# A change to a kernel

A Trainium2 kernel in raw Bass. Each change is traced through the code before it is run; then its result is given, and at the end why.

## The inputs

From the reference program:

~~~python
D_MODEL = 1024
BATCH = 1
SEQ = 256
DEPTH = 1
GDN_HEADS = 8
GDN_DK = 128
GDN_DV = 128
GDN_CONV = 4
GDN_CHUNK = 64
NSA_HEADS = 8
NSA_GROUPS = 2
NSA_DH = 128
CMP_BLOCK = 32
CMP_STRIDE = 16
CMP_HIDDEN = 256
SEL_BLOCK = 64
SEL_TOPN = 16
WINDOW = 512
NSA_Q_BLOCK = 32
FORCE_BONUS = 1000.0
REL_BUCKETS = 32
REL_MAX_DIST = 1024
FFN_HIDDEN = ((8 * D_MODEL + 3 * 256 - 1) // (3 * 256)) * 256
NORM_EPS = 1e-6
GDN_QK_W = GDN_HEADS * GDN_DK
GDN_V_W = GDN_HEADS * GDN_DV
NSA_W = NSA_HEADS * NSA_DH
NSA_KV_W = NSA_GROUPS * NSA_DH
IN_SPLITS = (GDN_QK_W, GDN_QK_W, GDN_V_W, GDN_V_W, GDN_HEADS, GDN_HEADS,
             NSA_W, 6 * NSA_KV_W, 3 * NSA_HEADS, 2 * D_MODEL)
IN_WIDTH = sum(IN_SPLITS)
kernel_name = "hybrid_gdn_nsa_gated_merge_swiglu"
_drawn_inputs = setup_inputs
def setup_inputs(seed: int = 0) -> dict:
    key = jax.random.key(seed)
    ks = jax.random.split(key, 21)
    L = DEPTH
    f32 = jnp.float32
    def nrm(k, shape, scale):
        return jax.random.normal(k, shape, f32) * scale
    dt = jnp.exp(jax.random.uniform(ks[5], (L, GDN_HEADS), f32, math.log(1e-3), math.log(1e-1)))
    return {
        "x": nrm(ks[0], (BATCH, SEQ, D_MODEL), 1.0),
        "norm1_w": 1.0 + nrm(ks[1], (L, D_MODEL), 0.02),
        "w_in": nrm(ks[2], (L, D_MODEL, IN_WIDTH), D_MODEL ** -0.5),
        "conv_w": nrm(ks[3], (L, GDN_CONV, 2 * GDN_QK_W + GDN_V_W), GDN_CONV ** -0.5),
        "a_log": jnp.log(jax.random.uniform(ks[4], (L, GDN_HEADS), f32, 1.0, 16.0)),
        "dt_bias": dt + jnp.log(-jnp.expm1(-dt)),
        "gdn_norm_w": 1.0 + nrm(ks[6], (L, GDN_DV), 0.02),
        "cmp_pe": nrm(ks[7], (L, 2, CMP_BLOCK, NSA_DH), 0.02),
        "cmp_w1": nrm(ks[8], (L, 2, CMP_BLOCK * NSA_DH, CMP_HIDDEN), (CMP_BLOCK * NSA_DH) ** -0.5),
        "cmp_w2": nrm(ks[9], (L, 2, CMP_HIDDEN, NSA_DH), CMP_HIDDEN ** -0.5),
        "q_norm_w": 1.0 + nrm(ks[10], (L, NSA_DH), 0.02),
        "k_norm_w": 1.0 + nrm(ks[11], (L, 3, NSA_DH), 0.02),
        "rel_bias": nrm(ks[12], (REL_BUCKETS, NSA_HEADS), 0.5),
        "w_proj_a": nrm(ks[13], (L, GDN_V_W, D_MODEL), GDN_V_W ** -0.5),
        "w_proj_b": nrm(ks[14], (L, NSA_W, D_MODEL), NSA_W ** -0.5),
        "w_out": nrm(ks[15], (L, D_MODEL, D_MODEL), D_MODEL ** -0.5),
        "norm2_w": 1.0 + nrm(ks[16], (L, D_MODEL), 0.02),
        "w_gate": nrm(ks[17], (L, D_MODEL, FFN_HIDDEN), D_MODEL ** -0.5),
        "w_up": nrm(ks[18], (L, D_MODEL, FFN_HIDDEN), D_MODEL ** -0.5),
        "w_down": nrm(ks[19], (L, FFN_HIDDEN, D_MODEL), FFN_HIDDEN ** -0.5),
    }
def setup_inputs(seed=0):
    import zlib
    import numpy as np
    out = dict(_drawn_inputs(seed))
    spreads = {}
    factors = {'norm1_w': 4.28,
     'gdn_norm_w': 8.0,
     'cmp_pe': 43.521,
     'q_norm_w': 8.0,
     'k_norm_w': 8.0,
     'norm2_w': 13.517,
     'rel_bias': 4.98}
    for name, (base, spread) in spreads.items():
        noise = np.random.default_rng([zlib.crc32(name.encode()), seed]).standard_normal(out[name].shape)
        drawn = base * np.exp(spread * noise) if base else spread * noise
        out[name] = jnp.asarray(drawn.astype(out[name].dtype))
    for name, factor in factors.items():
        out[name] = (out[name] * factor).astype(out[name].dtype)
    return out
~~~

## The kernel

This version passes the check below. Parts that the changes do not touch are left out, as marked.

~~~python
import math
from contextlib import ExitStack
import concourse.bass as bass
import numpy as np
from concourse import mybir
D_MODEL, SEQ = 1024, 256
HEADS, DH = 8, 128
GROUPS = 2
CMP_BLOCK, CMP_STRIDE, CMP_HIDDEN = 32, 16, 256
NCMP = SEQ // CMP_STRIDE - CMP_BLOCK // CMP_STRIDE + 1
CONV = 4
REL_BUCKETS, REL_MAX_DIST = 32, 1024
FFN = ((8 * D_MODEL + 3 * 256 - 1) // (3 * 256)) * 256
EPS = 1e-6
P = 128
TT = SEQ // P
KT = D_MODEL // P
CW = 256
LEVELS = int(math.log2(P))
# ... lines 20 to 28 left out
ROW_N1, ROW_N2, ROW_GDN, ROW_QN, ROW_KN, ROW_PE = 0, KT, 2 * KT, 2 * KT + 1, 2 * KT + 2, 2 * KT + 5
NROWS = ROW_PE + 2 * CMP_BLOCK
# ... lines 31 to 37 stand in the diff
    out += [("wo", i) for i in range(4)]
    nf = FFN // P
# ... lines 40 to 45 left out
CHUNKS = weight_chunks()
AT = {k: n for n, k in enumerate(CHUNKS)}
# ... lines 48 to 58 left out
SPLIT = [n for n, (k, _) in enumerate(CHUNKS) if k not in UNSPLIT]
SPLIT_NO = {n: s for s, n in enumerate(SPLIT)}
LAST_OF_KIND = (("pb", 3),)
# ... lines 62 to 69 stand in the diff
NB = 4
GRING = 3
def stage_use(name, b):
# ... lines 73 to 101 stand in the diff
                 c_ident, c_upper, c_negmask, c_levels, c_onehot, c_rowvalid, bias_rows, sub_a, sub_d, sub_dt, out):
    f32, f32r, i32, u8 = mybir.dt.float32, mybir.dt.float32r, mybir.dt.int32, mybir.dt.uint8
    ALU, ACT, AX = mybir.AluOpType, mybir.ActivationFunctionType, mybir.AxisListType
    ctx = ExitStack()
    with ctx:
        KB = 1024
        base = 16512
        cursor = [base]
        def at(name, addr, shape, dt=f32):
            return nc.alloc_sbuf_tensor_at(name, shape, dt, offset=addr)
# ... lines 112 to 118 left out
        NRAW, NSPL = 3, 2
# ... lines 120 to 136 left out
        kT, qT, vT, kn, ET, AXb, ATb, Db, DTb = (ar(i, n) for i, n in enumerate(
# ... lines 138 to 154 left out
        g_hi = [ar(8, f"g_hi{i}", (P, SEQ), f32r, off=i * KB) for i in range(4)]
        g_lo = [ar(8, f"g_lo{i}", (P, SEQ), f32r, off=(4 + i) * KB) for i in range(4)]
        out_sb = ar(1, "out_sb", (P, TT, D_MODEL))
# ... lines 158 to 164 stand in the diff
        sub_t = at("sub_t", z_at + 6 * KB, [P, SUB * SUB])
        sub_tt = at("sub_tt", z_at + 7 * KB, [P, SUB * SUB])
# ... lines 167 to 169 left out
        vs, vw = own("vs", [P, TT, GROUPS, DH]), own("vw", [P, TT, GROUPS, DH])
        sc_at = take(4 * KB)
        sc = [at(f"sc{i}", sc_at + i * 2 * KB, [P, 2, SEQ]) for i in range(2)]
        sub_x = at("sub_x", sc_at + 2 * KB, [P, 512])
# ... lines 174 to 179 stand in the diff
        rows_b = at("rows_b", sc_at + 512, [NROWS, P])
        wsm = at("wsm", sc_at + KB, [P, KT, NSMALL])
        wsm_hi = at("wsm_hi", pt_at, [P, KT, NSMALL], f32r)
# ... lines 183 to 187 left out
        vc = at("vc", cursor[0] - KB, [P, DH])
# ... lines 189 to 200 left out
        col = {n: own("c_" + n, [P, HEADS, TT]) for n in (
# ... lines 202 to 215 left out
        def sem(name):
            return ctx.enter_context(nc.semaphore(name))
# ... lines 218 to 223 left out
        x_in, vec_in, ident_in, const_in, levels_in, small_in, misc_in = sem("x_in"), sem("vec_in"), sem("ident_in"), sem("const_in"), sem("levels_in"), sem("small_in"), sem("misc_in")
# ... lines 225 to 227 left out
        ones_set, relb_set, d_init = sem("ones_set"), sem("relb_set"), sem("d_init")
        dve_step, act_step = sem("dve_step"), sem("act_step")
        pre_pe, pre_dve, pre_act = sem("pre_pe"), sem("pre_dve"), sem("pre_act")
        xss, xn_done = sem("xss"), sem("xn_done")
        tr_ready, h_hi_done, h_lo_done = sem("tr_ready"), sem("h_hi_done"), sem("h_lo_done")
        conv_acc, conv_done, conv_sq, colsum = (sem(n) for n in ("conv_acc", "conv_done", "conv_sq", "colsum"))
        cols_ready, rk_ready, rq_ready, rn_ready = sem("cols_ready"), sem("rk_ready"), sem("rq_ready"), sem("rn_ready")
        g_mm = sem("g_mm")
        g_out = [sem(f"g_out{i}") for i in range(GRING)]
        et_ready, kf_ready, ss_ready, on_ready = (sem(n) for n in (
            "et_ready", "kf_ready", "ss_ready", "on_ready"))
# ... lines 239 to 244 stand in the diff
        flat_done = sem("flat_done")
        m_pe, m_out = sem("m_pe"), sem("m_out")
        hid_raw, hid_mm, hid_th, hid_done, pc_s, pc_e = (sem(n) for n in ("hid_raw", "hid_mm", "hid_th", "hid_done", "pc_s", "pc_e"))
        l_mm, s_done, e_done, p_done, t_mm, t_out, v_mm, v_out = (sem(n) for n in (
            "l_mm", "s_done", "e_done", "p_done", "t_mm", "t_out", "v_mm", "v_out"))
        ya_hi_done, ya_lo_done, yb_hi_done, yb_lo_done = (sem(n) for n in ("ya_hi_done", "ya_lo_done", "yb_hi_done", "yb_lo_done"))
        mg_done, pa_done, pb_read, mix_done, mix_hi_done, mix_lo_done = (sem(n) for n in (
            "mg_done", "pa_done", "pb_read", "mix_done", "mix_hi_done", "mix_lo_done"))
        gside, uside = sem("gside"), sem("uside")
        x1_rstd, rows_mm, rows_out, dn_last = sem("x1_rstd"), sem("rows_mm"), sem("rows_out"), sem("dn_last")
        x1_done, gsum_done, usum_done, sg_done, gu_done, g_hi_done, g_lo_done, fin = (sem(n) for n in (
# ... lines 256 to 302 left out
        def wait_use(eng, name, b):
            u = stage_use(name, b)
# ... lines 305 to 310 stand in the diff
            return col[name][:, 2 * b:2 * b + 2, :].rearrange("p h t -> p (h t)")
        def wide_col(name, b):
            return pcol(name, b).unsqueeze(2).to_broadcast([P, 4, P])
        block = ctx.enter_context(nc.Block())
        @block.sync
        def _(sp):
            sp.dma_start(x_sb[:], x[0].rearrange("(t p) d -> p t d", p=P)).then_inc(x_in, 16)
            sp.dma_start(ident[:], c_ident).then_inc(ident_in, 16)
            def load_chunk(n):
# ... lines 320 to 326 left out
                for where, src in chunk_source(n):
                    r = raw[n % NRAW]
                    dst = r[:, :, where] if where is not None else r[:].rearrange("p k c -> p (k c)").rearrange("p (k c) -> p k c", k=2)
# ... lines 330 to 348 left out
        def _(pool):
# ... lines 350 to 352 left out
            nc.gpsimd.memset(relb[:], 1.0).then_inc(relb_set, 1)
# ... lines 354 to 360 stand in the diff
            pool.wait_ge(hi_done, 1)
            nc.gpsimd.tensor_tensor(w_lo[0][:, KT // 2:, :], raw[0][:, KT // 2:, :], w_hi[0][:, KT // 2:, :].bitcast(f32),
                                    ALU.subtract).then_inc(first_lo, 1)
            for k in range(8):
# ... lines 365 to 367 left out
                src = (kT if k < 4 else qT)[:, 4 * (k % 4):4 * (k % 4) + 4, :]
                nc.gpsimd.tensor_tensor(csq[k % 4][:].rearrange("p a (t c) -> p (a t) c", t=TT), src, src, ALU.mult).then_inc(conv_sq, 1)
            pool.dma_start(levels[:], c_levels).then_inc(levels_in, 16)
            pool.wait_ge(conv_done, 12)
            pool.wait_ge(csum_mm, 2)
# ... lines 373 to 393 stand in the diff
            pool.dma_start(sub_d, sub_t[:]).then_inc(sub_back, 16)
# ... lines 395 to 397 left out
            pool.wait_ge(d_init, 2)
# ... lines 399 to 404 stand in the diff
        @block.scalar
        def _(act):
            count = [0]
            def link(ins):
                count[0] += 1
                ins.then_inc(act_step, 1)
                act.wait_ge(act_step, count[0])
# ... lines 412 to 418 left out
            def split_hi(n):
                if n not in SPLIT_NO:
                    return
                s = SPLIT_NO[n]
                act.wait_ge(raw_in[n % NRAW], 16 * loads_before(n))
                if s >= NSPL:
                    act.wait_ge(half_done, 2 * SPLIT[s - NSPL] + 2)
                nc.scalar.activation(w_hi[s % NSPL][:], raw[n % NRAW][:], ACT.Copy).then_inc(hi_done, 1)
# ... lines 427 to 446 left out
                nc.scalar.activation(small_ch[:], ps[7][0:NSMALL, 0:SEQ], ACT.Copy).then_inc(small_raw, 1)
            def small_gates():
                act.wait_ge(cols_ready, 1)
                link(nc.scalar.activation(col["t0"][:], col["t0"][:], ACT.Exp))
                act.wait_ge(misc_in, 96)
                nc.scalar.activation(par[:, 0, :], par[:, 0, :], ACT.Exp)
                nc.scalar.activation(col["t0"][:], col["t0"][:], ACT.Ln, bias=ones[:, 0:1]).then_inc(pre_act, 1)
            def decay_factors():
                act.wait_ge(cols_ready, 2)
                nc.scalar.activation(col["eg"][:], col["gc"][:], ACT.Exp)
                nc.scalar.activation(col["kf"][:], col["gl"][:], ACT.Exp)
                nc.scalar.activation(col["beta"][:], small[:, :, HEADS:2 * HEADS].rearrange("p t h -> p h t"), ACT.Tanh, scale=0.5)
                nc.scalar.activation(gates[:], small[:, :, 2 * HEADS:], ACT.Tanh, scale=0.5).then_inc(pre_act, 1)
            def evacuate(n):
# ... lines 461 to 477 left out
                if kind in ("gk", "gq", "gv"):
# ... lines 479 to 484 left out
                    for a in range(2):
                        ins = nc.scalar.activation(cacc[k % 2][:, a, :], bank[:, a, :], ACT.Copy, scale=tap(k, a, CONV - 1))
# ... lines 487 to 505 left out
                elif kind in ("vs", "vw"):
                    dst = vs if kind == "vs" else vw
# ... lines 508 to 518 left out
            def evacuate_late(n):
# ... lines 520 to 529 left out
                elif kind == "gu":
                    act.wait_ge(gu_done, i + 1)
                    if i >= 4:
                        act.wait_ge(half_done, 2 * AT["dn", (i - 4) // 2] + 1 + i % 2)
                    nc.scalar.activation(g_hi[i % 4][:], gu[i % 2][:], ACT.Copy).then_inc(g_hi_done, 1)
            def conv_step(k):
                    act.wait_ge(conv_acc, k + 1)
                    dst = (kT, qT, vT)[k // 4][:, 4 * (k % 4):4 * (k % 4) + 4, :]
                    nc.scalar.activation(dst, cacc[k % 2][:].rearrange("p a (t c) -> p (a t) c", t=TT), ACT.Silu).then_inc(conv_done, 1)
            def gdn(name):
                for b in range(NB):
                    u = stage_use(name, b)
                    bank, done = gdn_ps[u % GRING], g_out[u % GRING]
                    b4 = bank[:].rearrange("p (q c) -> p q c", q=4)
# ... lines 544 to 551 stand in the diff
                    elif name == "w0":
                        act.wait_ge(g_mm, u + 1)
                        link(nc.scalar.activation(problems(AXb, b)[:, 0:4:2, :], b4[:, 0:2, :], ACT.Copy))
                        nc.scalar.activation(problems(Db, b)[:, 1:4:2, :], b4[:, 2:4, :], ACT.Copy, scale=-1.0).then_inc(done, 1)
                    elif name == "v1":
                        act.wait_ge(g_mm, u + 1)
                        link(nc.scalar.activation(problems(AXb, b)[:, 1:4:2, :], b4[:, 0:2, :], ACT.Copy))
                        for hh in range(2):
                            h = 2 * b + hh
                            ins = nc.scalar.activation(problems(Db, b)[:, 2 * hh + 1, :], b4[:, 2 + hh, :], ACT.Copy,
# ... lines 562 to 569 left out
            def misc(m):
                if m in (TURN_KS, TURN_KW):
                    act.wait_ge(m_pe, m + 1)
                    j = 0 if m == TURN_KS else 1
                    dst = (ksT, kwT)[j][:].rearrange("p g (t c) -> p t g c", t=TT)
# ... lines 575 to 623 left out
            for n in range(len(CHUNKS) + 1):
# ... lines 625 to 627 left out
                else:
                    conv_phase = n <= FIRST_STAGE_SLOT
                    if not conv_phase and n != AT["gu", 1]:
# ... lines 631 to 637 stand in the diff
                        evacuate(n - 1)
                    if CHUNKS[n - 1] not in LAST_OF_KIND:
# ... lines 640 to 653 left out
                if n == AT["mga", 1]:
                    act.wait_ge(zs_done, 4 + NB)
# ... lines 656 to 661 stand in the diff
                    for name in slot_stages(n, half):
                        gdn(name)
                    if n - 1 in (AT["cmpk", 3], AT["cmpv", 3]) and half == 1:
# ... lines 665 to 669 left out
                if n == AT["pa", 0]:
                    act.wait_ge(g_mm, NB * len(STAGES))
# ... lines 672 to 677 left out
        def _(dve):
            count = [0]
            def link(ins):
                count[0] += 1
                ins.then_inc(dve_step, 1)
                dve.wait_ge(dve_step, count[0])
            def split_lo(n):
                if n not in SPLIT_NO:
                    return
                s = SPLIT_NO[n]
                dve.wait_ge(raw_in[n % NRAW], 16 * loads_before(n))
                dve.wait_ge(hi_done, s + 1)
                nc.vector.tensor_tensor(w_lo[s % NSPL][:], raw[n % NRAW][:], w_hi[s % NSPL][:].bitcast(f32),
                                        ALU.subtract).then_inc(lo_done, 1)
# ... lines 692 to 738 left out
                dve.wait_ge(pre_act, 1)
                nc.vector.tensor_tensor(wsm_lo[:], wsm[:], wsm_hi[:].bitcast(f32), ALU.subtract).then_inc(pre_dve, 1)
            def small_columns():
                dve.wait_ge(small_mm, 1)
                link(nc.vector.tensor_copy(small[:].rearrange("p t c -> p (t c)"), ps[7][:, 256:256 + TT * NSMALL]))
                dve.wait_ge(misc_in, 96)
                a = small[:, :, 0:HEADS].rearrange("p t h -> p h t")
                link(nc.vector.tensor_tensor(col["t1"][:], a, par[:, 1, :].unsqueeze(2).to_broadcast([P, HEADS, TT]), ALU.add))
                link(nc.vector.tensor_scalar(col["t2"][:], col["t1"][:], -1.0, None, ALU.mult))
                nc.vector.tensor_tensor(col["t0"][:], col["t1"][:], col["t2"][:], ALU.min).then_inc(cols_ready, 1)
                link(nc.vector.tensor_scalar(col["t1"][:], col["t1"][:], 0.0, None, ALU.max))
            def small_gates():
                dve.wait_ge(pre_act, 2)
                link(nc.vector.tensor_tensor(col["t1"][:], col["t1"][:], col["t0"][:], ALU.add))
                nc.vector.scalar_tensor_tensor(col["g"][:], col["t1"][:], -1.0, par[:, 0, :].unsqueeze(2).to_broadcast([P, HEADS, TT]), ALU.mult, ALU.mult).then_inc(pre_dve, 1)
            def decay_factors():
                dve.wait_ge(pre_pe, 5)
                link(nc.vector.tensor_copy(col["gc"][:].rearrange("p h t -> p (h t)"), ps[7][:, 384:400]))
                nc.vector.tensor_tensor(col["gl"][:].rearrange("p h t -> p (h t)"), ps[7][:, 400:416],
                                        col["gc"][:].rearrange("p h t -> p (h t)"), ALU.subtract).then_inc(cols_ready, 1)
# ... lines 759 to 761 left out
                nc.vector.tensor_scalar(col["nbeta"][:], col["beta"][:], -1.0, None, ALU.mult)
                nc.vector.tensor_scalar(gates[:], gates[:], 0.5, 0.5, ALU.mult, ALU.add)
                link(nc.vector.tensor_tensor(col["kf"][:, :, 1], col["beta"][:, :, 1], col["eg"][:, :, 1], ALU.mult))
            def conv(k):
                dve.wait_ge(copied, k + 1)
                step = [0, 0]
                for j in range(CONV - 1):
                    for a in range(2):
                        acc, src = cacc[k % 2][:, a, :], cin[k % 2]
                        if j:
                            dve.wait_ge(dve_step, step[a])
                        ins = nc.vector.scalar_tensor_tensor(acc, src[:, a, j:j + SEQ], tap(k, a, j), acc, ALU.mult, ALU.add)
                        if (j, a) == (CONV - 2, 1):
                            ins.then_inc(conv_acc, 1)
                        else:
                            count[0] += 1
                            step[a] = count[0]
                            ins.then_inc(dve_step, 1)
# ... lines 780 to 785 left out
            def gdn(name):
                for b in range(NB):
# ... lines 788 to 794 stand in the diff
                        for q in range(4):
                            ins = nc.vector.scalar_tensor_tensor(problems(ET, b)[:, q, :], b4[:, q, :], pcol("gc", b)[:, q:q + 1],
                                                                 negmask[:], ALU.subtract, ALU.add)
                        ins.then_inc(done, 1)
                        if b == NB - 1:
                            stage_columns()
                    elif name == "kt":
                        nc.vector.tensor_tensor(problems(kn, b), b4, wide_col("rk", b), ALU.mult).then_inc(done, 1)
# ... lines 803 to 814 stand in the diff
                            dve.wait_ge(levels_in, 16)
                        c = level_columns(name)
                        m = levels[:, l + (LEVELS if name[0] == "Z" else 0), c].unsqueeze(1).to_broadcast([P, 4, c.stop - c.start])
                        nc.vector.copy_predicated(problems(Db if name[0] == "Y" else DTb, b)[:, :, c], m, b4[:, :, c]).then_inc(done, 1)
                    elif name == "s1":
                        link(nc.vector.tensor_copy(problems(Db, b)[:, 0:4:2, :], b4[:, 0:2, :]))
                        nc.vector.tensor_tensor(problems(kT, b)[:, 0:4:2, :], b4[:, 2:4, :],
                                                pcol("rq", b)[:, 0:4:2].unsqueeze(2).to_broadcast([P, 2, P]), ALU.mult).then_inc(done, 1)
                    elif name == "o1":
                        nc.vector.tensor_tensor(problems(kT, b)[:, 1:4:2, :], b4[:, 0:2, :], problems(Db, b)[:, 1:4:2, :],
                                                ALU.add).then_inc(done, 1)
                        wait_use(dve, "o1", b)
                        nc.vector.tensor_tensor(problems(kT, b)[:, 1:4:2, :], problems(kT, b)[:, 1:4:2, :],
                                                pcol("rq", b)[:, 1:4:2].unsqueeze(2).to_broadcast([P, 2, P]), ALU.mult).then_inc(o_ready, 1)
                    elif name == "ot":
                        dve.wait_ge(zs_done, 4)
                        z = zsT[:, 2 * b:2 * b + 2, :].rearrange("p h (t c) -> p (h t) c", t=TT)
# ... lines 832 to 839 stand in the diff
                view = lambda t, o, *dims: bass.AP(t[:].tensor, o, [[t.shape[1], P]] + [list(d) for d in dims])
                down = SUB + 1
                dve.wait_ge(sub_in, 16)
# ... lines 843 to 861 stand in the diff
                            ins = nc.vector.tensor_reduce(view(sub_t, low(f), (SUB, n), (1, n)), view(sub_x, j * n ** 3, (n * n, n), (n, n), (1, n)),
                                                          AX.X, ALU.add)
                        if n == 8 and left is sub_t:
                            ins.then_inc(solved, 1)
# ... lines 866 to 868 left out
                nc.vector.tensor_copy(view(sub_tt, 0, (SUB, SUB), (1, SUB)), view(sub_t, 0, (1, SUB), (SUB, SUB))).then_inc(solved, 1)
# ... lines 870 to 876 left out
            def flatten(c):
# ... lines 878 to 884 left out
                for r in range(2):
                    for g in range(GROUPS):
                        src = cmp_raw[:, c, g, :].rearrange("p (n j) -> p j n", j=CMP_STRIDE)[:, :, r:r + NCMP]
# ... lines 888 to 895 left out
            def misc(m):
# ... lines 897 to 905 left out
                elif m == TURN_LC:
# ... lines 907 to 927 left out
                    for t in range(TT):
                        ins = nc.vector.tensor_tensor(by_t[:, t], by_t[:, t], g0[:, t, :, :, 0], ALU.mult)
# ... lines 930 to 1002 left out
            for n in range(len(CHUNKS) + 1):
# ... lines 1004 to 1006 left out
                else:
                    if n > FIRST_STAGE_SLOT and n != AT["gu", 1]:
                        evacuate(n - 1)
                    if CHUNKS[n - 1] in LAST_OF_KIND:
                        evacuate_late(n - 1)
# ... lines 1012 to 1018 stand in the diff
                    if CHUNKS[n - 1][0] == "wo" and n < AT["gu", 0]:
                        i = CHUNKS[n - 1][1]
# ... lines 1021 to 1043 left out
                if n == 7:
                    dve.wait_ge(csum_tr, 1)
                    inverse_norm("rk", head_sums, 1.0, EPS, 1.0).then_inc(rk_ready, 1)
                    dve.wait_ge(rk_ready, 1)
                if n == 11:
                    dve.wait_ge(csum_tr, 2)
                    inverse_norm("rq", head_sums, 1.0, EPS, DH ** -0.5).then_inc(rq_ready, 1)
                    dve.wait_ge(rq_ready, 1)
# ... lines 1052 to 1057 stand in the diff
                        solve_diagonal()
                    if half == 1 and n - 1 in (AT["cmpk", 3], AT["cmpv", 3]):
                        hidden(0 if n - 1 == AT["cmpk", 3] else 1)
                    if half == 0:
                        if n == AT["ks", 0]:
# ... lines 1063 to 1069 stand in the diff
                        if n == AT["kw", 0] + 1:
                            keys(1)
                        if n == AT["kc", 0] + 1:
# ... lines 1073 to 1092 left out
        def _(pe):
# ... lines 1094 to 1112 left out
            transpose(ps[7][:, 0:CONV * 24], rows_a[:], CONV * 24).then_inc(pre_pe, 1)
# ... lines 1114 to 1120 stand in the diff
                pe.wait_ge(pre_dve, 4)
                for k in range(KT):
# ... lines 1123 to 1133 left out
            def half_chunk(n, half):
                kind, i = CHUNKS[n]
                if n in SPLIT_NO:
                    s = SPLIT_NO[n]
                    hi, lo = w_hi[s % NSPL], w_lo[s % NSPL]
# ... lines 1139 to 1239 left out
            def gdn(name):
                for b in range(NB):
# ... lines 1242 to 1246 left out
                    b4 = gdn_ps[u % GRING][:].rearrange("p (q c) -> p q c", q=4)
                    p4 = lambda t: problems(t, b)
                    mm = lambda q, lhsT, rhs, start=True, stop=True: pe.matmul(b4[:, q, :], lhsT, rhs, start=start, stop=stop)
                    if name == "row":
# ... lines 1251 to 1253 left out
                        for q in range(4):
                            last = mm(q, pcol("g", b)[:, q:q + 1].to_broadcast([P, P]), upper[:])
                    elif name in ("kt", "vt"):
# ... lines 1257 to 1297 stand in the diff
                        pe.wait_ge(kf_ready, b + 1)
# ... lines 1299 to 1302 left out
                    elif name == "s1":
                        wait_use(pe, "w0", b)
                        wait_use(pe, "kq", b)
# ... lines 1306 to 1320 left out
                    last.then_inc(g_mm, 1)
            def misc(m):
# ... lines 1323 to 1328 left out
                        last = transpose(log_ps[:, q * P:(q + 1) * P], key_tok[:, j, q, :])
# ... lines 1330 to 1335 stand in the diff
                                             start=(a == 0), stop=(a == 1))
                elif m == W2_V:
# ... lines 1338 to 1351 left out
                elif m in (TURN_LC, TURN_PC):
                    for b in range(2 * TT):
                        src = sc[0][:].rearrange("p a c -> p (a c)")[:, b * P:(b + 1) * P] if m == TURN_LC else pc[:, b].rearrange("p c n -> p (c n)")
                        last = transpose(log_ps[:, b * P:(b + 1) * P], src)
                last.then_inc(m_pe, 1)
            def unit(i):
# ... lines 1358 to 1378 left out
                if i >= 3:
# ... lines 1380 to 1387 left out
                    rows = slice(32 * (h // 2), 32 * (h // 2) + kk)
# ... lines 1389 to 1470 left out
~~~

## The check

Each version is built for the chip and then run in the instruction-level simulator with its race detector on. The run must end, and the outputs must be finite and agree with the reference within bounds. A version can fail by a data race, a semaphore race, a deadlock, NaN or inf, wrong values, a read of memory that it has not written, or a refusal by the build. The simulator fills memory that was never written with NaN and refuses most reads of bytes that still belong to an earlier tile.

## Change 1, to the kernel above

~~~diff
--- before.py
+++ after.py
@@ -31,7 +31,8 @@
 def weight_chunks():
     out = [("gk", i) for i in range(4)] + [("gq", i) for i in range(4)] + [("gv", i) for i in range(4)]
     out += [("kc", 0), ("vc", 0), ("cmpk", 0), ("cmpk", 1), ("nq", 0), ("nq", 1), ("cmpk", 2), ("nq", 2), ("nq", 3), ("cmpk", 3)]
-    out += [("ks", 0), ("kw", 0)] + [("cmpv", i) for i in range(4)] + [("vs", 0), ("vw", 0)] + [("gz", i) for i in range(4)]
+    out += [("ks", 0), ("kw", 0), ("cmpv", 0), ("vs", 0), ("cmpv", 1), ("vw", 0), ("cmpv", 2), ("gz", 0), ("cmpv", 3)]
+    out += [("gz", i) for i in range(1, 4)]
     out += [("mga", 0), ("mga", 1), ("pa", 0), ("mga", 2), ("pa", 1), ("mga", 3), ("pa", 2), ("pa", 3)]
     for i in range(4):
         out += [("mgb", i), ("pb", i)]
@@ -62,8 +63,7 @@
 SUB = 16
 NSUB = P // SUB
 FIRST_LEVEL = int(math.log2(SUB))
-STAGES = ["row", "kt", "vt", "knT", "gram", "kq", "m1t", "at"]
-BEFORE_SOLVE, SOLVE_AFTER, SOLVE_GAP = len(STAGES), 5, 15
+STAGES = ["row", "kt", "vt", "knT", "gram", "kq"]
 for _l in range(FIRST_LEVEL, LEVELS):
     STAGES += [f"X{_l}"] + ([f"Y{_l}", f"T{_l}"] if _l < LEVELS - 1 else [f"Z{_l}"])
 STAGES += ["w0", "s1", "v1", "o1", "ot"]
@@ -73,29 +73,30 @@
     return NB * STAGES.index(name) + b
 FIRST_STAGE_SLOT = AT["gv", 3] + 1
 UNITS = [(h, t) for h in range(HEADS) for t in range(TT)]
-FIRST_UNIT_SLOT = AT["gz", 1]
+FIRST_UNIT = 2 * AT["gz", 2] + 1
+STAGE_AT = {("kc", 0, 1): "row", ("vc", 0, 0): "kt", ("vc", 0, 1): "vt", ("cmpk", 0, 0): "knT", ("cmpk", 0, 1): "gram", ("cmpk", 1, 0): "kq",
+            ("cmpv", 0, 0): "X4", ("vs", 0, 0): "Y4", ("vs", 0, 1): "T4", ("cmpv", 1, 0): "X5", ("vw", 0, 0): "Y5", ("vw", 0, 1): "T5",
+            ("cmpv", 2, 0): "X6", ("gz", 0, 0): "Z6", ("gz", 0, 1): "w0", ("cmpv", 3, 0): "s1", ("gz", 1, 0): "v1", ("gz", 1, 1): "o1",
+            ("mga", 0, 1): "ot"}
 def slot_stages(n, half):
-    if (n, half) == (AT["mga", 0], 1):
-        return ["ot"]
-    i = 2 * (n - FIRST_STAGE_SLOT) + half - 1
-    if BEFORE_SOLVE <= i < BEFORE_SOLVE + SOLVE_GAP:
-        return []
-    i -= SOLVE_GAP if i >= BEFORE_SOLVE else 0
-    return [STAGES[i]] if 0 <= i < len(STAGES) - 1 else []
-EARLY_SPLIT = {AT["nq", 1]: AT["nq", 2], AT["nq", 3]: AT["ks", 0]}
+    where = CHUNKS[n] + (half,) if n < len(CHUNKS) else None
+    return [STAGE_AT[where]] if where in STAGE_AT else []
+EARLY_SPLIT = {AT["nq", 1]: AT["nq", 2], AT["nq", 3]: AT["ks", 0], AT["kw", 0]: AT["vs", 0],
+               AT["vs", 0]: AT["vw", 0], AT["vw", 0]: AT["gz", 0], AT["gz", 0]: AT["gz", 1]}
+LATE_IN_SLOT = (AT["vs", 0], AT["vw", 0], AT["gz", 0])
 def slot_splits(n):
     if n in EARLY_SPLIT:
         return [EARLY_SPLIT[n]]
     return [] if n + 1 in EARLY_SPLIT.values() else [n + 1]
 def slot_solves(n, half):
-    return 2 * (n - FIRST_STAGE_SLOT) + half - 1 == BEFORE_SOLVE + SOLVE_AFTER
+    return (n, half) == (AT["nq", 1], 0)
 W2_K, TURN_KC, TURN_KS, LOGITS_C, TURN_KW, TURN_LC, TURN_PC, W2_V = range(8)
-MISC_SLOTS = {W2_K: (AT["kw", 0], 0), TURN_KC: (AT["cmpv", 0], 0), TURN_KS: (AT["cmpv", 0], 1), LOGITS_C: (AT["cmpv", 1], 0),
-              TURN_KW: (AT["cmpv", 1], 1), TURN_LC: (AT["vs", 0], 0), TURN_PC: (AT["vw", 0], 0), W2_V: (AT["vw", 0], 1)}
+MISC_SLOTS = {W2_K: (AT["kw", 0], 0), TURN_KC: (AT["cmpv", 0], 0), TURN_KS: (AT["cmpv", 0], 1), LOGITS_C: (AT["vs", 0], 0),
+              TURN_KW: (AT["vs", 0], 1), TURN_LC: (AT["vw", 0], 1), TURN_PC: (AT["gz", 0], 1), W2_V: (AT["gz", 2], 0)}
 def slot_misc(n, half):
     return [m for m, where in MISC_SLOTS.items() if where == (n, half)]
 def slot_units(n, half):
-    i = 2 * (n - FIRST_UNIT_SLOT) + half
+    i = 2 * n + half - FIRST_UNIT
     return [i] if 0 <= i < len(UNITS) + 3 else []
 def hybrid_block(nc, x, norm1_w, w_in, conv_w, a_log, dt_bias, gdn_norm_w, cmp_pe, cmp_w1, cmp_w2,
                  q_norm_w, k_norm_w, rel_bias, w_proj_a, w_proj_b, w_out, norm2_w, w_gate, w_up, w_down,
@@ -158,7 +159,6 @@
         pmix = ar(8, "pmix", (P, 2, SEQ))
         z_at = cursor[0]
         zsT = own("zsT", [P, HEADS, SEQ])
-        cmp2 = at("cmp2", z_at, [P, 2, 2, DH])
         kc = at("kc", z_at + 2 * KB, [NCMP, GROUPS, DH])
         pc = at("pc", z_at + 3 * KB, [P, 2 * TT, 4, 32])
         sub_m = at("sub_m", z_at + 5 * KB, [P, SUB * SUB])
@@ -174,6 +174,7 @@
         pt_at = take(4 * KB)
         pt = [at(f"pt{i}", pt_at + i * 2 * KB, [P, 4, P]) for i in range(2)]
         sc.append(ar(1, "sc2", (P, 2, SEQ)))
+        cmp2 = at("cmp2", pt_at + 2 * KB, [P, 2, 2, DH])
         hid = at("hid", pt_at, [P, 2, 2, 32])
         hid_tok = at("hid_tok", pt_at + KB, [P, CW])
         rows_a = at("rows_a", sc_at, [CONV * 24, P])
@@ -239,6 +240,8 @@
         sub_out, sub_in, solved, sub_back, diag_in = (sem(n) for n in (
             "sub_out", "sub_in", "solved", "sub_back", "diag_in"))
         small_raw, small_mm = sem("small_raw"), sem("small_mm")
+        ss_fold = sem("ss_fold")
+        cmp2_in, et_scaled, kb_ready = sem("cmp2_in"), sem("et_scaled"), sem("kb_ready")
         o_ready, of_ready, zt, zs_done = sem("o_ready"), sem("of_ready"), sem("zt"), sem("zs_done")
         nq_sq = sem("nq_sq")
         key_in, key_n = sem("key_in"), sem("key_n")
@@ -305,6 +308,11 @@
             eng.wait_ge(g_out[u % GRING], u // GRING + 1)
         def level_columns(name):
             return {f"X{LEVELS - 1}": slice(0, P // 2), f"Z{LEVELS - 1}": slice(P // 2, P)}.get(name, slice(0, P))
+        def level_tiles(l):
+            s = 2 << l
+            if l < LEVELS - 1:
+                return [(slice(s * d, s * d + s),) * 2 for d in range(P // s)]
+            return [(slice(0, P // 2), slice(P // 2, P))]
         def problems(t, b):
             return t[:, 4 * b:4 * b + 4, :]
         def pcol(name, b):
@@ -354,7 +362,6 @@
             pool.wait_ge(relb_set, 1)
             pool.dma_start(relb[0:REL_BUCKETS, :], rel_bias).then_inc(misc_in, 16)
             pool.dma_start(onehot[:], c_onehot).then_inc(misc_in, 16)
-            pool.dma_start(cmp2[:], cmp_w2[0].rearrange("c (k p) d -> p c k d", p=P)).then_inc(misc_in, 16)
             pool.dma_start(rowvalid[:], c_rowvalid).then_inc(misc_in, 16)
             pool.dma_start(par[:, 0, :], a_log[0:1, :].to_broadcast([P, HEADS])).then_inc(misc_in, 16)
             pool.dma_start(par[:, 1, :], dt_bias[0:1, :].to_broadcast([P, HEADS])).then_inc(misc_in, 16)
@@ -373,21 +380,28 @@
             pool.wait_ge(ident_in, 16)
             pool.wait_ge(pre_dve, 3)
             pool.dma_start(bias_rows, bias_v[:].unsqueeze(1).to_broadcast([HEADS, 32, 384])).then_inc(bias_out, 16)
-            nc.gpsimd.memset(Db[:], 0.0).then_inc(d_init, 1)
-            nc.gpsimd.memset(DTb[:], 0.0).then_inc(d_init, 1)
+            for b in range(NB):
+                pool.wait_ge(et_ready, b + 1)
+                nc.gpsimd.tensor_tensor(problems(ET, b), problems(ET, b), wide_col("rk", b), ALU.mult).then_inc(et_scaled, 1)
+            for b in range(NB):
+                wait_use(pool, "kt", b)
+                nc.gpsimd.tensor_tensor(problems(AXb, b), problems(kn, b), wide_col("nbeta", b), ALU.mult).then_inc(kb_ready, 1)
             pool.wait_ge(bias_out, 16)
             for a in range(4):
                 pool.dma_start(bias_g[32 * a:32 * a + 32, :, :],
                                bass.AP(bias_rows.tensor, P - 1 - 32 * a, [[383, 32], [384 * 32, HEADS], [1, SEQ]])).then_inc(bias_in, 16)
+            pool.dma_start(cmp2[:], cmp_w2[0].rearrange("c (k p) d -> p c k d", p=P)).then_inc(cmp2_in, 16)
+            nc.gpsimd.memset(Db[:], 0.0).then_inc(d_init, 1)
+            nc.gpsimd.memset(DTb[:], 0.0).then_inc(d_init, 1)
             for b in range(NB):
-                pool.wait_ge(g_mm, stage_use("knT", b) + 1)
+                pool.wait_ge(kb_ready, b + 1)
                 nc.gpsimd.tensor_tensor(problems(kn, b), problems(kn, b), wide_col("kf", b), ALU.mult).then_inc(kf_ready, 1)
             rows = lambda t, s: t[s * SUB:(s + 1) * SUB, :, s * SUB:(s + 1) * SUB]
             cells = lambda d, s: bass.AP(d.tensor, s * 16 * SUB * SUB, [[SUB, SUB], [SUB * SUB, 16], [1, SUB]])
             for b in range(NB):
-                wait_use(pool, "m1t", b)
+                wait_use(pool, "gram", b)
             for s in range(NSUB):
-                pool.dma_start(cells(sub_a, s), rows(AXb, s)).then_inc(sub_out, 16)
+                pool.dma_start(cells(sub_a, s), rows(ATb, s)).then_inc(sub_out, 16)
             pool.wait_ge(sub_out, 16 * NSUB)
             pool.dma_start(sub_m[:], sub_a).then_inc(sub_in, 16)
             pool.wait_ge(solved, 1)
@@ -399,6 +413,13 @@
             for s in range(NSUB):
                 pool.dma_start(rows(Db, s), cells(sub_d, s)).then_inc(diag_in, 16)
                 pool.dma_start(rows(DTb, s), cells(sub_dt, s)).then_inc(diag_in, 16)
+            pool.wait_ge(ss_ready, NB)
+            for level in range(7):
+                w = DH >> (level + 1)
+                if level:
+                    pool.wait_ge(ss_fold, level)
+                to = kn[:, :, 0:w] if w > 1 else col["ss"][:].rearrange("p h t -> p (h t)").unsqueeze(2)
+                nc.gpsimd.tensor_tensor(to, kn[:, :, 0:w], kn[:, :, w:2 * w], ALU.add).then_inc(ss_fold, 1)
             for b in range(NB):
                 pool.wait_ge(of_ready, 1)
                 nc.gpsimd.tensor_tensor(problems(kT, b), problems(kT, b), wide_col("of", b), ALU.mult).then_inc(on_ready, 1)
@@ -544,8 +565,8 @@
                     if name == "row":
                         act.wait_ge(done, u // GRING + 1)
                         nc.scalar.activation(problems(ET, b), problems(ET, b), ACT.Exp).then_inc(et_ready, 1)
-                    elif name in ("knT", "at") or name[0] in "XT":
-                        dst = {"k": kT, "a": ATb, "X": AXb, "T": DTb}[name[0]]
+                    elif name == "knT" or name[0] in "XT":
+                        dst = {"k": ATb, "X": AXb, "T": DTb}[name[0]]
                         act.wait_ge(g_mm, u + 1)
                         c = level_columns(name)
                         nc.scalar.activation(problems(dst, b)[:, :, c], b4[:, :, c], ACT.Copy).then_inc(done, 1)
@@ -631,7 +652,7 @@
                         evacuate(n - 1)
                     if CHUNKS[n - 1] in LAST_OF_KIND:
                         evacuate_late(n - 1)
-                    if n + 1 < len(CHUNKS):
+                    if n + 1 < len(CHUNKS) and n not in LATE_IN_SLOT:
                         for m in slot_splits(n):
                             split_hi(m)
                     if conv_phase or n == AT["gu", 1]:
@@ -656,6 +677,9 @@
                     for b in range(NB):
                         nc.scalar.activation(ya_hi[:, 2 * b:2 * b + 2, :], zsT[:, 2 * b:2 * b + 2, :], ACT.Copy).then_inc(ya_hi_done, 1)
                 for half in range(2):
+                    if half == 1 and n in LATE_IN_SLOT:
+                        for m in slot_splits(n):
+                            split_hi(m)
                     if n - 1 in (AT["cmpk", 3], AT["cmpv", 3]) and half == 0:
                         act.wait_ge(half_done, 2 * n)
                         nc.scalar.activation(hid_tok[:], ps[6][:, 0:CW], ACT.Copy).then_inc(hid_raw, 1)
@@ -788,7 +812,7 @@
                     u = stage_use(name, b)
                     bank, done = gdn_ps[u % GRING], g_out[u % GRING]
                     b4 = bank[:].rearrange("p (q c) -> p q c", q=4)
-                    mine = name in ("row", "kt", "vt", "gram", "kq", "m1t", "s1", "o1", "ot") or name[0] in "YZ"
+                    mine = name in ("row", "kt", "vt", "gram", "kq", "s1", "o1", "ot") or name[0] in "YZ"
                     if mine:
                         dve.wait_ge(g_mm, u + 1)
                     if name == "row":
@@ -803,12 +827,10 @@
                     elif name == "vt":
                         nc.vector.tensor_tensor(problems(vT, b), b4, wide_col("beta", b), ALU.mult).then_inc(done, 1)
                     elif name == "gram":
-                        dve.wait_ge(et_ready, b + 1)
-                        nc.vector.tensor_tensor(problems(AXb, b), b4, problems(ET, b), ALU.mult).then_inc(done, 1)
+                        dve.wait_ge(et_scaled, b + 1)
+                        nc.vector.tensor_tensor(problems(ATb, b), b4, problems(ET, b), ALU.mult).then_inc(done, 1)
                     elif name == "kq":
                         nc.vector.tensor_tensor(problems(ET, b), b4, problems(ET, b), ALU.mult).then_inc(done, 1)
-                    elif name == "m1t":
-                        nc.vector.tensor_tensor(problems(AXb, b), b4, wide_col("nbeta", b), ALU.mult).then_inc(done, 1)
                     elif name[0] in "YZ":
                         l = int(name[1:])
                         if l == FIRST_LEVEL and b == 0:
@@ -832,8 +854,7 @@
                         nc.vector.scalar_tensor_tensor(z, b4, zw[:], z, ALU.mult, ALU.mult).then_inc(zs_done, 1)
             def output_factor():
                 f = lambda n: col[n][:].rearrange("p h t -> p (h t)")
-                dve.wait_ge(ss_ready, NB)
-                link(nc.vector.tensor_reduce(f("ss"), kn[:], AX.X, ALU.add))
+                dve.wait_ge(ss_fold, 7)
                 link(nc.vector.tensor_scalar(f("t1"), f("ss"), 1.0 / DH, EPS, ALU.mult, ALU.add))
                 rsqrt(f("of"), f("t1"), f("t2"), of_ready)
             def solve_diagonal():
@@ -843,19 +864,20 @@
                 link(nc.vector.memset(sub_t[:], 0.0))
                 link(nc.vector.memset(view(sub_t, 0, (down, SUB)), 1.0))
                 four = (4 * down, 4)
-                link(nc.vector.tensor_copy(view(sub_t, SUB, four), view(sub_m, SUB, four)))
+                link(nc.vector.tensor_copy(view(sub_t, SUB, four), view(sub_m, 1, four)))
                 for r in (2, 3):
                     link(nc.vector.tensor_tensor(view(sub_x, 0, (r * r, 4), (r, r), (1, r)), view(sub_t, 0, four, (1, r), (SUB, r)),
-                                                 view(sub_m, r * SUB, four, (0, r), (1, r)), ALU.mult))
+                                                 view(sub_m, r, four, (0, r), (SUB, r)), ALU.mult))
                     link(nc.vector.tensor_reduce(view(sub_t, r * SUB, four, (1, r)), view(sub_x, 0, (r * r, 4), (r, r), (1, r)), AX.X, ALU.add))
                 for n in (4, 8):
                     firsts = range(0, SUB, 2 * n)
                     low = lambda f: f * down + n * SUB
                     for left in (sub_m, sub_t):
                         for j, f in enumerate(firsts):
-                            lo = low(f) if left is sub_m else (f + n) * down
+                            lo = f * down + n if left is sub_m else (f + n) * down
                             ro = f * down if left is sub_m else low(f)
-                            ins = nc.vector.tensor_tensor(view(sub_x, j * n ** 3, (n * n, n), (n, n), (1, n)), view(left, lo, (SUB, n), (0, n), (1, n)),
+                            r, c = (1, SUB) if left is sub_m else (SUB, 1)
+                            ins = nc.vector.tensor_tensor(view(sub_x, j * n ** 3, (n * n, n), (n, n), (1, n)), view(left, lo, (r, n), (0, n), (c, n)),
                                                           view(sub_t, ro, (0, n), (1, n), (SUB, n)), ALU.mult)
                         link(ins)
                         for j, f in enumerate(firsts):
@@ -1012,7 +1034,7 @@
                     if n == AT["gu", 0]:
                         h_low(KT, ROW_N2, (KT - 2, KT - 1))
                     if n + 1 < len(CHUNKS):
-                        for m in slot_splits(n):
+                        for m in () if n in LATE_IN_SLOT else slot_splits(n):
                             split_lo(m)
                     if n == AT["gu", 1]:
                         evacuate(n - 1)
@@ -1052,6 +1074,9 @@
                 for half in range(2):
                     if (n, half) == (FIRST_STAGE_SLOT, 0):
                         conv(n - 1)
+                    if half == 1 and n in LATE_IN_SLOT:
+                        for m in slot_splits(n):
+                            split_lo(m)
                     for name in slot_stages(n, half):
                         gdn(name)
                     if slot_solves(n, half):
@@ -1063,7 +1088,7 @@
                             dve.wait_ge(colsum, 4)
                             inverse_norm("rn", ps[7][:, 0:16], 1.0 / DH, EPS, 1.0).then_inc(rn_ready, 1)
                             dve.wait_ge(rn_ready, 1)
-                        if n == AT["gz", 1]:
+                        if n == AT["gz", 2]:
                             output_factor()
                         if n == AT["ks", 0] + 1:
                             keys(0)
@@ -1114,7 +1139,7 @@
             transpose(ps[7][:, P:P + NROWS], rows_b[:], NROWS).then_inc(pre_pe, 1)
             pe.wait_ge(xn_done, TT)
             to_channels(xn_sb, range(KT))
-            pe.wait_ge(misc_in, 96)
+            pe.wait_ge(misc_in, 80)
             pe.matmul(ps[6][0:HEADS, 0:384], relb[:], onehot[:], start=True, stop=True).then_inc(pre_pe, 1)
             def small_columns():
                 pe.wait_ge(pre_act, 1)
@@ -1257,41 +1282,41 @@
                         pe.wait_ge(conv_done, b + 1 + (8 if name == "vt" else 0))
                         for q in range(4):
                             last = transpose(b4[:, q, :], p4(kT if name == "kt" else vT)[:, q, :])
-                    elif name in ("knT", "m1t", "at", "ot") or name[0] == "T":
+                    elif name in ("knT", "ot") or name[0] == "T":
                         if name[0] == "T":
                             src, before = Db, f"Y{name[1:]}"
                         else:
-                            src, before = {"knT": (kn, "kt"), "m1t": (AXb, "gram"), "at": (AXb, "m1t"), "ot": (kT, None)}[name]
+                            src, before = (AXb, None) if name == "knT" else (kT, None)
                         if before:
                             wait_use(pe, before, b)
                         else:
-                            pe.wait_ge(on_ready, b + 1)
+                            pe.wait_ge(kb_ready if name == "knT" else on_ready, b + 1)
                         for q in range(4):
                             last = transpose(b4[:, q, :], p4(src)[:, q, :])
                     elif name in ("gram", "kq"):
                         wait_use(pe, "knT", b)
                         for q in range(4):
-                            last = mm(q, p4(kT)[:, q, :], p4(kT if name == "gram" else qT)[:, q, :])
+                            last = mm(q, p4(kT)[:, q, :], p4(ATb if name == "gram" else qT)[:, q, :])
                     elif name[0] == "X":
                         l = int(name[1:])
                         if l == FIRST_LEVEL:
                             pe.wait_ge(diag_in, 32 * NSUB)
                         else:
                             wait_use(pe, f"Y{l - 1}", b)
-                        c = level_columns(name)
                         for q in range(4):
-                            last = pe.matmul(b4[:, q, c], p4(ATb)[:, q, :], p4(Db)[:, q, c], start=True, stop=True)
+                            for i, o in level_tiles(l):
+                                last = pe.matmul(b4[o, q, i], p4(ATb)[i, q, o], p4(Db)[i, q, i], start=True, stop=True)
                     elif name[0] in "YZ":
                         l = int(name[1:])
                         wait_use(pe, f"X{l}", b)
                         if l > FIRST_LEVEL:
                             wait_use(pe, f"T{l - 1}", b)
                         for q in range(4):
-                            if name[0] == "Y":
-                                last = mm(q, p4(DTb)[:, q, :], p4(AXb)[:, q, :])
-                            else:
-                                c = level_columns(name)
-                                last = pe.matmul(b4[:, q, c], p4(AXb)[:, q, :], p4(DTb)[:, q, c], start=True, stop=True)
+                            for i, o in level_tiles(l):
+                                if name[0] == "Y":
+                                    last = pe.matmul(b4[o, q, i], p4(DTb)[o, q, o], p4(AXb)[o, q, i], start=True, stop=True)
+                                else:
+                                    last = pe.matmul(b4[i, q, o], p4(AXb)[o, q, i], p4(DTb)[o, q, o], start=True, stop=True)
                     elif name == "w0":
                         wait_use(pe, f"Z{LEVELS - 1}", b)
                         wait_use(pe, "vt", b)
@@ -1330,6 +1355,7 @@
                 elif m == W2_K:
                     pe.wait_ge(hid_done, 1)
                     pe.wait_ge(rk_ready, 1)
+                    pe.wait_ge(cmp2_in, 16)
                     for g in range(GROUPS):
                         for a in range(2):
                             last = pe.matmul(log_ps[0:NCMP, g * DH:(g + 1) * DH], hid[:, 0, a, g * 16:g * 16 + NCMP], cmp2[:, 0, a, :],
~~~

### Trace

1. Diff inventory.
- `weight_chunks` interleaves cmpv with vs, vw and gz0.
- STAGES drops m1t and at. STAGE_AT, EARLY_SPLIT, LATE_IN_SLOT, MISC_SLOTS and FIRST_UNIT re-place the work.
- `cmp2` moves from z_at to pt_at + 2 KB. Its DMA moves later on the Pool queue and now increments `cmp2_in` instead of `misc_in`.
- New semaphores: `ss_fold`, `cmp2_in`, `et_scaled`, `kb_ready`.
- Pool scales ET by rk, builds AXb = kn*nbeta, memsets Db/DTb later, and DMAs the sub-blocks from ATb.
- Pool folds kn into ss.
- ACT sends knT into ATb. DVE writes gram into ATb. The diagonal solve reads a transposed sub_m.
- PE waits `misc_in` at 80. The X/Y/Z matmuls become diagonal tiles.
- W2_K waits `cmp2_in` 16.

2. Gram algebra. Does the new ATb equal the old one? Old: G[i,j]·exp(gc_j−gc_i), transposed, times nbeta_j, transposed back. New: kT stays raw, ATb after knT holds nbeta_j·kn_j, and `mm(q, kT, ATb)` gives raw k_i · nbeta_j·kn_j. ET was multiplied by rk on partition i. The product is the old ATb. kq uses raw kT and the scaled ET, which matches too.

3. Ordering of those buffers. Pool's ET multiply follows `et_ready` b+1, which follows DVE's row write, after `rk_ready` in DVE program order. `nbeta` is written in `stage_columns`, with a linked instruction behind it, before DVE's kt, and Pool waits `wait_use(pool, "kt", b)`. PE knT waits `kb_ready` b+1. DVE overwrites ATb(b) only after `g_mm` u+1, so PE's reads are done. Pool's kn*kf waits `kb_ready`, and AXb was the printed remaining reader. These close.

4. Tiles. l=4: s=32, four tiles, each with row tile 32d and output partitions 32d. l=5: s=64, two tiles. l=6: X writes b4[64:128, q, 0:64]. Z writes b4[0:64, q, 64:128] = AXb[64:128, 0:64]ᵀ @ DTb[64:128, 64:128], which is (D22·X)ᵀ. Do different row tiles meet in one bank and quadrant? The Trainium skill's PSUM page puts the measured collision at one bank × quadrant; here each quadrant is fed by one row tile. The whole-bank ACT copies take finite stale data off the blocks, since kt and gram wrote whole banks. Y/Z read only blocks, and `copy_predicated` masks the rest.

5. Solve. sub_m is now A transposed. `view(sub_m, 1, four)` reads (0,1) of Aᵀ, which is (1,0) of A. For r=2 the base is r, with inner steps SUB, so it walks column r. For n=4, f=0: lo=4 with row step 1 and column step 16, so elements (c, 4+r). This is the lower block transposed, as needed.

6. cmp2 placement. It holds 2·2·128·4 = 2048 bytes at pt_at+2 KB, the same bytes as pt[1]. hid ends at 512 bytes and hid_tok at 2 KB. W2_V runs at (gz2, 0) and the first unit at (gz2, 1), so pt[1] is reused after PE has passed W2_V. gz0 is evacuated at slot cmpv3 into z_at..+2 KB, which cmp2 has left. kc and pc are last turned by (gz0, 1), before gz1's evacuation.

7. Splits. Numbering from kc=0: kw 11, cmpv0 12, vs 13, cmpv1 14, vw 15, cmpv2 16, gz0 17, cmpv3 18, gz1 19. Slot 13 splits 15, whose raw buffer came from chunk 12, finished by then. The w_hi wait is for kw. Slots 15 and 17 behave the same way. Chunks 14, 16 and 18 split nothing, because 15, 17 and 19 are EARLY_SPLIT values. No cycle appears.

8. Fold. w runs 64, 32, 16, 8, 4, 2, 1. Each level after the first waits for the previous count; level 6 writes ss and makes `ss_fold` 7, which DVE awaits. Shapes are [P,16,w]. This closes.

9. `misc_in`. Old increments on Pool: relb, onehot, cmp2, rowvalid, par row 0, par row 1, six DMAs = 96. The removed line is `pool.dma_start(cmp2[:], ...).then_inc(misc_in, 16)`. Five remain = 80. PE's wait became `pe.wait_ge(misc_in, 80)`. Are the other waits changed? DVE `small_columns` keeps `dve.wait_ge(misc_in, 96)` and ACT `small_gates` keeps `act.wait_ge(misc_in, 96)`; neither is in a hunk. Could a left-out line supply a sixth increment? All six old increments are printed and sum exactly to the old threshold. A seventh unordered one would have made the old 96 insufficient for relb and par, because DMAs complete in no fixed order. The printed lines show none.

10. Consequence. `misc_in` stops at 80. DVE has issued `tensor_copy(small...)` and then blocks at 96. It never writes t0, so `cols_ready` stays at 0. ACT waits `act.wait_ge(cols_ready, 1)`, so `pre_act` 2 is missing. The gc columns never form, row never completes, `et_ready` stays 0, and Pool stops at `pool.wait_ge(et_ready, 1)`. Pool issues the cmp2 DMA only after that wait, and that DMA would raise `cmp2_in` anyway. Nothing can raise `misc_in` further, so every engine ends up waiting.

11. Weighing. The new arithmetic, tiles, placements and splits hold on the printed lines. The two thresholds left at 96 against a total of 80 stop the kernel on every schedule, before the first GDN stage. The forecast is a hang. The only reservation is a left-out increment of `misc_in`.

Verdict before the run: it deadlocks (chance of passing: 6 in 100).

### Result

The version deadlocked.

~~~text
DeadlockException: Deadlock detected!
simulate(): machine quiescent with 11 timeline(s) still parked — deadlock:
  Core 0: DVE is stuck at I-1703 (TensorTensor, kernel.py:770): misc_in (Sem116) is 80 and must be >= 96. Everything found on this core that adds to it has run; PL I-485 (DMACopy, kernel.py:367) is the last in program order.
  Core 0: PE is stuck at I-3423 (EventSemaphore, just before kernel.py:1121): hi_done (Sem103) is 6 and must be >= 7. ACT I-688 (Activation, kernel.py:447) would add 1, but comes 6 instructions after I-681, where ACT is stuck; 72 more instructions would add to it.
  Core 0: SP is stuck at I-218 (EventSemaphore, just before kernel.py:338): hi_done (Sem103) is 6 and must be >= 7. ACT I-688 (Activation, kernel.py:447) would add 1, but comes 6 instructions after I-681, where ACT is stuck; 72 more instructions would add to it.
  Core 0: ACT is stuck at I-681 (Activation, kernel.py:471): cols_ready (Sem141) is 0 and must be >= 1. DVE I-1707 (TensorTensor, kernel.py:772) would add 1, but comes 2 instructions aft
~~~

## Trying a fix

Steps 9 and 10 of the trace found this fault: `misc_in` is 80 after Pool's last increment, while the DVE wait in `small_columns` still asks for 96. ACT waits for `cols_ready`, and the `hi_done` waits of PE and SP stand behind ACT. The wait in ACT's `small_gates` carries the same old 96.

~~~diff
--- before.py
+++ after.py
@@ -470,5 +470,5 @@
                 act.wait_ge(cols_ready, 1)
                 link(nc.scalar.activation(col["t0"][:], col["t0"][:], ACT.Exp))
-                act.wait_ge(misc_in, 96)
+                act.wait_ge(misc_in, 80)
                 nc.scalar.activation(par[:, 0, :], par[:, 0, :], ACT.Exp)
                 nc.scalar.activation(col["t0"][:], col["t0"][:], ACT.Ln, bias=ones[:, 0:1]).then_inc(pre_act, 1)
@@ -766,5 +766,5 @@
                 dve.wait_ge(small_mm, 1)
                 link(nc.vector.tensor_copy(small[:].rearrange("p t c -> p (t c)"), ps[7][:, 256:256 + TT * NSMALL]))
-                dve.wait_ge(misc_in, 96)
+                dve.wait_ge(misc_in, 80)
                 a = small[:, :, 0:HEADS].rearrange("p t h -> p h t")
                 link(nc.vector.tensor_tensor(col["t1"][:], a, par[:, 1, :].unsqueeze(2).to_broadcast([P, HEADS, TT]), ALU.add))
~~~

Five DMAs of 16 still raise `misc_in`, so 80 is their full total and covers both `par` rows; `cmp2` has its own wait on `cmp2_in`. Both printed waits at 96 now pass, and the chain through `cols_ready` can run. The risk is a second fault hidden so far: a wait at 96 in a left-out line, or a race in the new tiles, the moved `cmp2` or the Pool fold. The printed lines show none, so a pass is more likely than not. Chance of passing: 72 in 100.

The patched version passed the check.

The run confirms the patch: both waits pass at 80, and no second fault showed in the simulator; the patched version was not run on a chip. This is a cure. 80 is the full count of the five loads that remain, so each wait still covers all of them, and no order is added. No part of the change and no overlap is given up. The two hunks were tested only together.

## Why change 1 failed

A wait above the sum of all increments of its semaphore never passes. That rule follows from the code and is confirmed by the message. Before the change the sixth load, that of `cmp2`, brought the sum to the threshold. A chip would hang too (not run): the Trainium skill's page "Debugging Trainium Hangs" names unsatisfiable semaphore waits as a cause.

The trace in hindsight. The forecast before the run was right, and by the real cause. Step 9 decided it, and its doubt about a left-out increment is settled: the message says that everything which adds to `misc_in` has run, at 80.

Step 10 is most likely false where it says "Pool stops at `pool.wait_ge(et_ready, 1)`". That wait follows `pool.wait_ge(conv_done, 12)`. With ACT stuck and `hi_done` at 6, the later conv chunks are likely never split (`UNSPLIT` is left out), so Pool most likely stops there or earlier. The message as printed is cut before any Pool entry.

Step 7's claim about the `w_hi` wait rests on the left-out `UNSPLIT`, and step 3's claim about `nbeta` and the link behind it rests partly on left-out lines. The patched version passed with both places unchanged.

To carry over. When a DMA is moved off a shared semaphore onto its own, recount the increments left and compare every wait on the old semaphore, on every engine, with the new total, including waits outside the diff.
